# Transformer stack: short convolution, latent attention, state-space hybrid, gated feed-forward layers

A Trainium2 kernel in Tile, and a series of changes to it. Each change is traced through the code, then its result is given.

The kernel keeps 256 rows of activations in two `self.x` tiles and runs a list of layers over them. Weights arrive by DMA in `raw` tiles, and `pump` (`start_sc` for the first tile) splits each into a high part `wh` on ScalarE and a low part `wl` on VectorE, so that three float32r matmuls replace one fp32 matmul. Temporaries rotate through the 36-slot `work` tag and through the `ps` tag, whose [128, 512] F32 tile fills one PSUM bank. In the hybrid layer `sums()` builds centred running sums of `dA`, and `seg` turns them into decay factors that multiply the masked products in `cb`. Semaphore waits derived from each tile's reads and writes order the engines, while `start_sc` fixes the order of ScalarE, VectorE and TensorE by hand.

## The inputs

The reference program's inputs, by name, type and shape:

~~~text
x: float32 [1, 256, 1024]
sc_w_in: float32 [1, 1024, 3072]
sc_conv_w: float32 [1, 3, 1024]
sc_w_out: float32 [1, 1024, 1024]
mla_w_dq: float32 [1, 1024, 384]
mla_g_q: float32 [1, 384]
mla_w_uq: float32 [1, 384, 1536]
mla_w_dkv: float32 [1, 1024, 320]
mla_g_kv: float32 [1, 256]
mla_w_uk: float32 [1, 256, 8, 128]
mla_w_uv: float32 [1, 256, 8, 128]
mla_w_o: float32 [1, 1024, 1024]
cf_w_pw1: float32 [0, 1024, 2048]
cf_b_pw1: float32 [0, 2048]
cf_dw_w: float32 [0, 31, 1024]
cf_dw_b: float32 [0, 1024]
cf_norm_g: float32 [0, 1024]
cf_norm_b: float32 [0, 1024]
cf_w_pw2: float32 [0, 1024, 1024]
cf_b_pw2: float32 [0, 1024]
ff_w1: float32 [2, 1024, 4096]
ff_w2: float32 [2, 4096, 1024]
ln_mix_g: float32 [2, 1024]
ln_mix_b: float32 [2, 1024]
ln_ff_g: float32 [2, 1024]
ln_ff_b: float32 [2, 1024]
ffn1_norm_2: float32 [1, 1024]
ffn1_w_gate_2: float32 [1, 1024, 2816]
ffn1_w_up_2: float32 [1, 1024, 2816]
ffn1_w_down_2: float32 [1, 2816, 1024]
mix_norm_2: float32 [1, 1024]
w_in_2: float32 [1, 1024, 4112]
conv_w_2: float32 [1, 4, 1536]
conv_b_2: float32 [1, 1536]
dt_bias_2: float32 [1, 16]
a_log_2: float32 [1, 16]
d_skip_2: float32 [1, 16]
ssd_norm_2: float32 [1, 1024]
rel_bias_2: float32 [1, 8, 513]
w_out_2: float32 [1, 1536, 1024]
ffn2_norm_2: float32 [1, 1024]
ffn2_w_gate_2: float32 [1, 1024, 2816]
ffn2_w_up_2: float32 [1, 1024, 2816]
ffn2_w_down_2: float32 [1, 2816, 1024]
final_norm_2: float32 [1024]
~~~

## The kernel

This version passes the check below. Parts that the changes do not touch are left out, as marked.

~~~python
from contextlib import ExitStack, nullcontext
import concourse.bass as bass
import concourse.tile as tile
from concourse import mybir
from concourse._compat import with_exitstack
from concourse.masks import make_identity
F32 = mybir.dt.float32
F32R = mybir.dt.float32r
BF16 = mybir.dt.bfloat16
AF = mybir.ActivationFunctionType
ALU = mybir.AluOpType
AX = mybir.AxisListType
ENG = mybir.EngineType
P = 128
D = 1024
S = 256
ALPHA = 4.0 ** 0.25
LN_EPS = 1e-5
MLA_EPS = 1e-6
RMS_EPS = 1e-5
D_FF = 4096
D_FF_2 = 2816
NEG = -1e30
MLA_SCALE = 192.0 ** -0.5
PRIO = 10
WARM = 6
HOLD = 5
SUB = 1024
RAW_BUFS = 4
W_BUFS = 11
WORK_BUFS = 36
BC_BUFS = 3
ALL = ("sc", "mlp0", "mla", "mlp1", "ffn1", "hyb", "ffn2")
def bank_heads(hh, b):
    return list(range(b, 8, 2)) if hh == 0 else [4 * (b // 2) + b % 2 + i for i in (0, 2)]
class Feat:
    def __init__(self, core, n):
        self.n = n
        m = (n + 1) // 2
        self.h = [core.work(F32R, "fh") for _ in range(m)]
        self.l = [core.work(F32R, "fl") for _ in range(m)]
    def full(self, k):
        s = slice((k % 2) * S, (k % 2) * S + S)
        return self.h[k // 2][:, s], self.l[k // 2][:, s]
    def half(self, k, hh):
        a = (k % 2) * S + hh * P
        return self.h[k // 2][:, a:a + P], self.l[k // 2][:, a:a + P]
    def pair(self, t, hh):
        s = slice(hh * P, hh * P + P)
        return (self.h[t].rearrange("p (c s) -> p c s", c=2)[:, :, s],
                self.l[t].rearrange("p (c s) -> p c s", c=2)[:, :, s])
class Wide:
    def __init__(self, core, n):
        self.n = n
        self.t = [core.work(F32R, "fx") for _ in range(n)]
    def both(self, k):
        return self.t[k]
    def full(self, k):
        return self.t[k][:, :S], self.t[k][:, S:]
    def half(self, k, hh):
        a = hh * P
        return self.t[k][:, a:a + P], self.t[k][:, S + a:S + a + P]
class Core:
    def __init__(self, ctx, tc, t, out, phases):
# ... lines 65 to 67 left out
        pool = lambda name, bufs, **kw: ctx.enter_context(tc.tile_pool(name=name, bufs=bufs, **kw))
# ... lines 69 to 76 left out
        self.ident = self.const.tile([P, P], F32, tag="ident", name="ident")
        make_identity(nc, self.ident)
        self.nhalf = self.const.tile([P, 1], F32, tag="nhalf", name="nhalf")
        nc.vector.memset(self.nhalf, -0.5)
        self.x = [self.const.tile([P, D], F32, tag=f"x{i}", name=f"x{i}") for i in range(2)]
# ... lines 82 to 85 left out
        self.wt = {}
        self.xT = None
        self.trq = []
        self.normq = []
    def work(self, dt=F32, name="wk"):
        return self.workp.tile([P, 512], dt, tag="work", name=name)
    def ps(self, name="ps"):
        return self.psp.tile([P, 512], F32, tag="ps", name=name)
    def small(self, n=16, name="sm", dt=F32):
        return self.smallp.tile([P, 32], dt, tag="small", name=name)[:, :n]
    def bc(self, src, n=D, name="bc"):
        t = self.bcp.tile([P, D], F32, tag="bc", name=name)
        self.nc.sync.dma_start(out=t[:, :n], in_=src.partition_broadcast(P))
        return t
    def w(self, name, k0, nk, n0, nn):
        ap = self.t[name][0] if len(self.t[name].shape) == 3 else self.t[name]
        return self.wap(ap, k0, nk, n0, nn)
    def wap(self, ap, k0, nk, n0, nn):
        return (ap[k0 * P:(k0 + nk) * P, n0:n0 + nn].rearrange("(k p) n -> p k n", p=P), nk, nn)
    def wx(self, ap, n0):
        two = [ap[k, n0 // S:n0 // S + 2].rearrange("b p (k n) -> p b k n", k=4) for k in range(2)]
        return [(two[k // 2][:, :, 2 * (k % 2):2 * (k % 2) + 2], 2, 512, True) for k in range(4)]
    def dma_ahead(self):
        while self.n_dma < len(self.plan) and self.n_dma < self.n_split + RAW_BUFS:
            src, nk, nn = self.plan[self.n_dma][:3]
            r = self.rawp.tile([P, SUB], F32, tag="raw", name="raw")
            if len(self.plan[self.n_dma]) > 3:
                self.nc.sync.dma_start(out=r.rearrange("p (b k n) -> p b k n", b=2, k=nk), in_=src)
            else:
                self.nc.sync.dma_start(out=r[:, :nk * nn].rearrange("p (k n) -> p k n", k=nk), in_=src)
            self.raw[self.n_dma] = r
            self.n_dma += 1
    def pump(self, n=99):
        nc = self.nc
        self.dma_ahead()
        while n > 0 and self.n_split < len(self.plan) and self.n_split < self.n_rel + W_BUFS:
# ... lines 122 to 124 left out
            h = self.whp.tile([P, SUB], F32R, tag="wh", name="wh")
            l = self.wlp.tile([P, SUB], F32R, tag="wl", name="wl")
            m = nk * nn
            with self.tc.issue_after(self.gate[i]) if i in self.gate else nullcontext():
                nc.scalar.copy(h[:, :m], r[:, :m])
            nc.vector.tensor_tensor(out=l[:, :m], in0=r[:, :m], in1=h[:, :m].bitcast(F32), op=ALU.subtract)
            if len(self.plan[i]) > 3:
                self.wt[i] = tuple(a.rearrange("p (b k n) -> p k b n", b=2, k=nk) for a in (h, l))
            else:
# ... lines 134 to 137 left out
    def take(self, n, ahead=99):
        self.pump(max(0, self.n_take + n + ahead - self.n_split))
        r = [self.wt.pop(self.n_take + i) for i in range(n)]
        self.n_take += n
        return r
    def rel(self, n=1):
        self.n_rel += n
    def mmx(self, out, x, w, start, stop):
        mm = self.nc.tensor.matmul
        mm(out, lhsT=x[0], rhs=w[0], start=start, stop=False)
        mm(out, lhsT=x[0], rhs=w[1], start=False, stop=False)
        mm(out, lhsT=x[1], rhs=w[0], start=False, stop=stop)
    def wcol(self, ps, xT, ws, c0):
        mm = self.nc.tensor.matmul
        parts = [(w[0][:, k, c0:c0 + P], w[1][:, k, c0:c0 + P]) for w in ws for k in range(w[0].shape[1])]
        for k, w in enumerate(parts):
            x = xT.full(k)
            mm(ps, lhsT=w[0], rhs=x[0], start=k == 0, stop=False)
            mm(ps, lhsT=w[0], rhs=x[1], start=False, stop=False)
        for k, w in enumerate(parts):
            mm(ps, lhsT=w[1], rhs=xT.full(k)[0], start=False, stop=k == len(parts) - 1)
    def wblock(self, ps, xT, ws, c0=0):
        for c in range(2):
            self.wcol(ps[:, c * S:(c + 1) * S], xT, ws, c0 + c * P)
    def wide(self, out, ws, c0):
        mm = self.nc.tensor.matmul
        xT, ps = self.xT, self.ps("wd")
        parts = [(w[0][:, k, c0:c0 + P], w[1][:, k, c0:c0 + P]) for w in ws for k in range(w[0].shape[1])]
        for k, w in enumerate(parts):
            mm(ps, lhsT=w[0], rhs=xT.both(k), start=k == 0, stop=False)
        for k, w in enumerate(parts):
            self.last_mm = mm(ps[:, :S], lhsT=w[1], rhs=xT.full(k)[0], start=False, stop=k == len(parts) - 1).ins
        self.nc.scalar.copy(out, ps[:, S:])
        self.nc.vector.tensor_tensor(out=out, in0=ps[:, :S], in1=out, op=ALU.add)
    def wide_block(self, ws, name):
        t = self.work(name=name)
        for c in range(2):
            self.wide(t[:, c * S:(c + 1) * S], ws, c * P)
        return t
    def xblock(self, ps, xT, hh, ws):
        parts = [(w[0][:, k], w[1][:, k]) for w in ws for k in range(w[0].shape[1])]
        for k, w in enumerate(parts):
            self.mmx(ps, xT.half(k, hh), w, k == 0, k == len(parts) - 1)
    def xwide(self, ps, xT, hh, ws, k0):
        out = ps.rearrange("p (b n) -> p b n", b=2)
        for i in range(4):
            w = ws[i // 2]
            self.mmx(out, xT.half(k0 + i, hh), (w[0][:, i % 2], w[1][:, i % 2]), k0 + i == 0, k0 + i == 7)
    def packed(self, ap, nk):
        return (ap.rearrange("p (k n) -> p k n", k=nk), nk, SUB // nk)
    def wi(self, ap, n0):
        return [self.packed(ap[k, n0 // S], 4) for k in range(2)]
    def split_to(self, src, h, l):
        self.nc.scalar.copy(h, src)
        self.nc.vector.tensor_tensor(out=l, in0=src, in1=h.bitcast(F32), op=ALU.subtract)
    def split_pairs(self, ps, m, feat, t0, hh):
        to = []
        if isinstance(feat, Wide):
            for i in range(m):
                h, l = feat.half(2 * t0 + i, hh)
                to.append((ps[:, i * P:(i + 1) * P], h, l))
            m = 0
        for i in range(0, m, 2):
            j = min(2, m - i)
            h, l = feat.pair(t0 + i // 2, hh)
            to.append((ps[:, i * P:(i + j) * P].rearrange("p (c s) -> p c s", c=j), h[:, :j], l[:, :j]))
        for src, h, l in to:
            self.nc.scalar.copy(h, src)
        for src, h, l in to:
            self.nc.vector.tensor_tensor(out=l, in0=src, in1=h.bitcast(F32), op=ALU.subtract)
    def transpose_split(self, src, feat, k0, hh, n):
        for g in range(0, n, 4):
            m = min(4, n - g)
            ps = self.ps("tp")
            for i in range(m):
                self.nc.tensor.transpose(ps[:, i * P:(i + 1) * P], src[g + i], self.ident)
            self.split_pairs(ps, m, feat, (k0 + g) // 2, hh)
    def silu_ahead(self, src):
        self.nc.scalar.activation(self.small(1, "sa"), src[:, :1], AF.Silu)
    def later(self, f):
        self.trq.append(f)
    def flush_norm(self):
        q, self.normq = self.normq, []
        for f in q:
            f()
    def flush(self):
        q, self.trq = self.trq, []
        for f in q:
            f()
    def rstd(self, var, eps, var2=None, name="rstd"):
        r = self.small(1, name)
        if var2 is None:
            self.nc.vector.tensor_scalar(out=r, in0=var, scalar1=eps, scalar2=None, op0=ALU.add)
        else:
            self.nc.vector.scalar_tensor_tensor(out=r, in0=var, scalar=eps, in1=var2, op0=ALU.add, op1=ALU.add)
        self.nc.gpsimd.tensor_tensor(out=r, in0=r, in1=self.nhalf, op=ALU.pow)
        return r
    def layer_norm(self, hh, acc, g, b):
        nc, x = self.nc, self.x[hh]
        st = self.small(12, "bn")
        for n in range(2):
            s = slice(n * 512, n * 512 + 512)
            nc.vector.scalar_tensor_tensor(out=x[:, s], in0=x[:, s], scalar=ALPHA, in1=acc[n], op0=ALU.mult, op1=ALU.add)
            nc.vector.bn_stats(st[:, n * 6:n * 6 + 6], x[:, s])
# ... lines 242 to 244 left out
        for n in range(2):
            s = slice(n * 512, n * 512 + 512)
            nc.vector.scalar_tensor_tensor(out=x[:, s], in0=x[:, s], scalar=mv[:, 0:1], in1=g[:, s], op0=ALU.subtract, op1=ALU.mult)
            last = nc.vector.scalar_tensor_tensor(out=x[:, s], in0=x[:, s], scalar=r, in1=b[:, s], op0=ALU.mult, op1=ALU.add)
        self.norm_end = last.ins
    def new_xT(self):
        self.xT = Wide(self, 8)
    def x_to_T(self, hh, src=None):
        src = src or [self.x[hh][:, k * P:(k + 1) * P] for k in range(8)]
        xT = self.xT
        self.transpose_split(src, xT, 0, hh, 8)
    def rms(self, hh, g, eps=RMS_EPS):
        nc, x = self.nc, self.x[hh]
        ss = self.small(2, "ss")
        hs = [self.work(name="rh") for _ in range(2)]
        for n in range(2):
            nc.scalar.activation(hs[n], x[:, n * 512:n * 512 + 512], AF.Square, scale=1.0 / 32.0, accum_out=ss[:, n:n + 1])
        r = self.rstd(ss[:, 0:1], eps, ss[:, 1:2])
        for n in range(2):
            s = slice(n * 512, n * 512 + 512)
            nc.vector.scalar_tensor_tensor(out=hs[n], in0=x[:, s], scalar=r, in1=g[:, s], op0=ALU.mult, op1=ALU.mult)
        self.last_h = hs
        return [hs[k // 4][:, (k % 4) * P:(k % 4 + 1) * P] for k in range(8)]
    def residual(self, hh, acc, c):
        nc, x = self.nc, self.x[hh]
        for n in range(2):
            s = slice(n * 512, n * 512 + 512)
            nc.vector.scalar_tensor_tensor(out=x[:, s], in0=acc[n], scalar=c, in1=x[:, s], op0=ALU.mult, op1=ALU.add)
    def prepare(self, hh):
        if self.next_gain is None:
            self.normq.append(lambda: self.x_to_T(hh))
        else:
            hs = self.rms(hh, self.g)
            self.normq.append(lambda: self.x_to_T(hh, hs))
    def out_chunk(self, acc, yT, k, hh, wt, first, last, ns=(0, 1)):
        for n in ns:
            s = slice(n * 512, n * 512 + 512)
            self.mmx(acc[n], yT.half(k, hh), (wt[0][:, 0, s], wt[1][:, 0, s]), first, last)
    def new_acc(self):
        return [[self.ps(f"acc{h}{n}") for n in range(2)] for h in range(2)]
    def plan_sc(self):
        p = []
        for b in range(4):
            for o in (1, 2, 0):
                p += [self.packed(self.t["sc_w_in"][0, (o * D + b * S) // P + c], 8) for c in range(2)]
        return p + [self.w("sc_w_out", k, 1, 0, D) for k in range(8)]
    def start_sc(self):
        nc = self.nc
        src, nk, nn = self.plan[0]
        raw = self.rawp.tile([P, SUB], F32, tag="raw", name="raw")
        wh = self.whp.tile([P, SUB], F32R, tag="wh", name="wh")
        wl = self.wlp.tile([P, SUB], F32R, tag="wl", name="wl")
        r, h, l = (a.rearrange("p (k n) -> p k n", k=nk) for a in (raw, wh, wl))
        half = (slice(0, nk // 2), slice(nk // 2, nk))
        for hh in range(2):
            nc.sync.dma_start(out=self.x[hh], in_=self.t["x"][0, hh * P:(hh + 1) * P, :])
        nc.sync.dma_start(out=r, in_=src)
        self.raw[0] = raw
        self.n_dma = 1
        self.dma_ahead()
        self.new_xT()
        xT = self.xT
        def hi(n):
            nc.scalar.copy(h[:, half[n]], r[:, half[n]])
        def lo(n):
            nc.vector.tensor_tensor(out=l[:, half[n]], in0=r[:, half[n]], in1=h[:, half[n]].bitcast(F32), op=ALU.subtract)
        with self.tc.manual_schedule(engines={ENG.Activation, ENG.DVE, ENG.PE}):
            ps = self.ps("warm")
            def warm(n):
                for i in range(n):
                    nc.tensor.matmul(ps[:, :P], lhsT=self.ident, rhs=self.ident, start=True, stop=True)
            def x_part(hh, n):
                self.transpose_split([self.x[hh][:, k * P:(k + 1) * P] for k in range(4 * n, 4 * n + 4)], xT, 4 * n, hh, 4)
            warm(WARM)
            x_part(0, 0)
            x_part(0, 1)
            warm(2)
            x_part(1, 0)
            hi(0)
            x_part(1, 1)
            warm(4)
            hi(1)
            lo(0)
            lo(1)
        self.raw.pop(0)
        self.wt[0] = (h, l)
        self.n_split = 1
        self.dma_ahead()
    def sc(self, fin):
        nc, xT = self.nc, self.xT
        cw = self.const.tile([P, 3, 8], F32, tag="sccw", name="sccw")
        nc.sync.dma_start(out=cw, in_=self.t["sc_conv_w"])
        vT = Feat(self, 8)
        for b in range(4):
            for o in range(3):
                g = self.work(name="g")
                for c in range(2):
                    self.wide(g[:, c * S:(c + 1) * S], self.take(1), 0)
                    self.rel()
                if o == 0:
                    c_sb = g
                elif o == 1:
# ... lines 347 to 349 left out
                    for c in range(2):
                        ct = 2 * b + c
                        uc, vc = u[:, c * S:(c + 1) * S], v[:, c * S:(c + 1) * S]
                        nc.scalar.activation(vc, uc, AF.Copy, scale=cw[:, 2, ct:ct + 1])
                        for j in (1, 2):
                            nc.vector.scalar_tensor_tensor(out=vc[:, j:], in0=uc[:, :S - j], scalar=cw[:, 2 - j, ct:ct + 1],
# ... lines 356 to 362 left out
            if b == 2:
                self.mla_constants()
        self.tail(self.new_acc(), [(vT, k) for k in range(8)], True, fin, 4)
    def constants(self):
        nc, const = self.nc, self.const
        if "hyb" not in self.phases:
            return
        wdt = self.work(name="wdt")[:, :128].rearrange("p (k n) -> p k n", k=8)
        nc.sync.dma_start(out=wdt, in_=self.t["w_dt_2"])
        self.wdt = const.tile([P, 8, 32], F32R, tag="wdt", name="wdt")
        self.split_to(wdt, self.wdt[:, :, :16], self.wdt[:, :, 16:])
        self.par = const.tile([P, 3, 16], F32, tag="ssdp", name="ssdp")
        for i, n in enumerate(("dt_bias_2", "a_log_2", "d_skip_2")):
            nc.sync.dma_start(out=self.par[:, i, :], in_=self.t[n][0].partition_broadcast(P))
        self.cw = const.tile([P, 5, 12], F32, tag="cw2", name="cw2")
        nc.sync.dma_start(out=self.cw[:, :4, :], in_=self.t["conv_w_2"])
        nc.sync.dma_start(out=self.cw[:, 4, :], in_=self.t["conv_b_2"])
        self.fcol = const.tile([P, 2, 8], F32, tag="fcol", name="fcol")
        for i in range(2):
            nc.vector.tensor_copy(self.fcol[64 * i:64 * i + 64, 0, :], self.par[64 * i:64 * i + 64, 2, i::2])
        self.one = const.tile([P, 1], F32, tag="one", name="one")
        nc.vector.memset(self.one, 1.0)
        self.tri = const.tile([P, P], F32, tag="tri", name="tri")
        nc.sync.dma_start(out=self.tri, in_=self.t["c_tri"])
        self.ur = const.tile([P, P], F32R, tag="ur", name="ur")
        nc.vector.tensor_scalar(out=self.ur, in0=self.tri, scalar1=-1.0, scalar2=1.0, op0=ALU.mult, op1=ALU.add)
        self.mc = const.tile([P, P], F32R, tag="mc", name="mc")
        m = self.tri[:, 63:64]
        nc.vector.tensor_scalar(out=self.mc, in0=self.tri, scalar1=m, scalar2=None, op0=ALU.subtract)
        self.pick = const.tile([P, 32], F32R, tag="pick", name="pick")
        nc.vector.tensor_copy(self.pick[:, 16:], m.to_broadcast([P, 16]))
        nc.vector.tensor_tensor(out=self.pick[:, :16], in0=self.ident[:, :16], in1=self.ident[:, 32:48], op=ALU.add)
    def mla_constants(self):
        nc = self.nc
        pt = self.const.tile([P, 896], F32, tag="mlap", name="mlap")
        gq, gkv = pt[:, :384], pt[:, 384:640]
        rt = pt[:, 640:].rearrange("p (h c r) -> p h c r", h=2, c=2)
        nc.sync.dma_start(out=gq, in_=self.t["mla_g_q"][0].partition_broadcast(P))
        nc.sync.dma_start(out=gkv, in_=self.t["mla_g_kv"][0].partition_broadcast(P))
        nc.sync.dma_start(out=rt, in_=self.t["c_rope"].rearrange("(h p) c r -> p h c r", p=P))
        self.mla_par = gq, gkv, rt
    def tail(self, acc, items, first, fin, flush_at):
        ws = self.take(len(items))
        self.load_norm()
        m = len(items) - 1
        for i, (f, k) in enumerate(items):
            self.out_chunk(acc[0], f, k, 0, ws[i], first and i == 0, i == m)
        fin(0, acc[0])
# ... lines 411 to 443 left out
    HEAD = 4
    TAIL = 5
# ... lines 446 to 459 left out
    def plan_mlp(self, i):
        w1, w2 = self.t["ff_w1"][2 * i:2 * i + 2], self.t["ff_w2"][i]
        f = {"a": lambda j: self.wi(w1, j * S), "b": lambda j: [self.wap(w2, 2 * j + k, 1, 0, D) for k in range(2)]}
        nb = D_FF // S
        o = self.mlp_order(nb, self.HEAD, self.TAIL) + [("b", j) for j in range(nb - self.TAIL, nb)]
        head = [x for j in range(0, self.HEAD, 2) for x in self.wx(w1, j * S)]
        return head + [x for c, j in o for x in f[c](j)]
    def relu2(self, ps, n=512):
        nc = self.nc
        r = self.work(name="r")
        nc.scalar.activation(r[:, :n], ps[:, :n], AF.Relu)
        r2 = self.work(name="r2")
        nc.scalar.activation(r2[:, :n], r[:, :n], AF.Square)
        return r2
# ... lines 474 to 484 left out
    def out_blocks(self, acc, f, j):
        ws = self.take(2)
        for hh in range(2):
            for k in range(2):
                self.out_chunk(acc[hh], f, k, hh, ws[k], j == 0 and k == 0, False)
        self.rel(2)
# ... lines 491 to 528 left out
    def plan_ffn(self, i):
        g, u = (self.t[f"ffn{i}_w_{n}_2"] for n in ("gate", "up"))
        d = self.t[f"ffn{i}_w_down_2"][0]
        nb = D_FF_2 // S
        f = {"a": lambda j: self.wi(g, j * S) + self.wi(u, j * S), "b": lambda j: [self.wap(d, 2 * j + k, 1, 0, D) for k in range(2)]}
        o = self.mlp_order(nb, self.HEAD2, self.TAIL2) + [("b", j) for j in range(nb - self.TAIL2, nb)]
        return self.wx(g, 0) + self.wx(u, 0) + [x for c, j in o for x in f[c](j)]
# ... lines 536 to 539 left out
        def gated(pg, pu):
            sg = self.work(name="sg")
            nc.scalar.activation(sg, pg, AF.Silu)
            p = self.work(name="gp")
            nc.vector.tensor_tensor(out=p, in0=sg, in1=pu, op=ALU.mult)
            return p
# ... lines 546 to 574 left out
    def plan_mla(self):
        p = [self.w("mla_w_dkv", k, n, 0, 320) for k, n in ((0, 3), (3, 3), (6, 2))]
        p += [self.w("mla_w_dq", 2 * k, 2, 0, 384) for k in range(4)]
        p += [self.w("mla_w_uv", k, 1, 0, D) for k in range(2)] + [self.w("mla_w_uk", k, 1, 0, D) for k in range(2)]
        p += [self.w("mla_w_uq", k, 1, g * 768, 768) for g in range(2) for k in range(3)]
        p += [self.w("mla_w_o", k, 1, 0, D) for k in range(8)]
        return p
# ... lines 582 to 590 left out
    def mla(self, fin):
# ... lines 592 to 601 left out
        def norm_part(ps, n, g, sc):
            h = self.work(name="ch")
            ss = self.small(1, "ss")
            nc.scalar.activation(h[:, :n], ps[:, :n], AF.Square, scale=sc, accum_out=ss)
            r = self.rstd(ss, MLA_EPS)
            nc.vector.scalar_tensor_tensor(out=h[:, :n], in0=ps[:, :n], scalar=r, in1=g, op0=ALU.mult, op1=ALU.mult)
            return h
        def chain_kv(hh, ps):
            h = norm_part(ps, 256, gkv, 1.0 / 16.0)
            self.rope(ps[:, 256:320].unsqueeze(1), kp[hh][:, 0:64].unsqueeze(1), hh, 1)
            nc.vector.tensor_copy(kp[hh][:, 64:], kp[hh][:, :64])
            def tr():
                self.transpose_split([h[:, i * P:(i + 1) * P] for i in range(2)], ckvT, 0, hh, 2)
            self.later(tr)
# ... lines 616 to 623 left out
        def chain_q(hh, ps):
            h = norm_part(ps, 384, gq, 384.0 ** -0.5)
            self.later(lambda: self.transpose_split([h[:, i * P:(i + 1) * P] for i in range(3)], cqT, 0, hh, 3))
# ... lines 627 to 656 left out
            def tr():
                tp = self.ps("tp")
                for i in range(4):
                    nc.tensor.transpose(tp[:, i * P:(i + 1) * P], qpe[:, i * P:(i + 1) * P], self.ident)
                for i in range(2):
                    nc.scalar.copy(qpeT[i].rearrange("p (c s) -> p c s", c=2)[:, :, hh * P:(hh + 1) * P],
                                   tp[:, i * S:(i + 1) * S].rearrange("p (c s) -> p c s", c=2))
            self.later(tr)
        def v_proj(hh, n):
            ps = self.ps("v")
            s = slice(n * 512, n * 512 + 512)
            for k in range(2):
                self.mmx(ps, ckvT.half(k, hh), (wuv[k][0][:, 0, s], wuv[k][1][:, 0, s]), k == 0, k == 1)
            vt[hh][n] = self.work(name="vt")
            nc.scalar.copy(vt[hh][n], ps)
        kT, qT, pt = {}, {}, {}
        def k_proj(g):
            for i in (2 * g, 2 * g + 1):
                ps = self.ps("kT")
                self.wblock(ps, ckvT, wuk, i * S)
                kT[i] = self.work(name="kT")
                nc.scalar.copy(kT[i], ps)
        def q_proj(g):
            for i in (2 * g, 2 * g + 1):
                ps = self.ps("qT")
                for c in range(2):
                    self.wcol(ps[:, c * S:(c + 1) * S], cqT, wuq[3 * g:3 * g + 3], ((2 * i + c) % 4) * 192)
                qT[i] = self.work(name="qT")
                nc.vector.tensor_copy(qT[i], ps)
        oT = Feat(self, 8)
        def mask(ps, nk):
            nc.vector.memset(ps.rearrange("p (h k) -> p h k", k=nk)[:64, :, nk - 64:], NEG)
# ... lines 689 to 701 left out
            def nope(i, start):
                h = heads[i]
                c = (h % 2) * S
                nc.tensor.matmul(o(i), lhsT=qT[h // 2][:, c + P:c + S], rhs=kT[h // 2][:, c:c + S], start=start, stop=not start)
            def rope(i, start):
                h = heads[i]
                c = ((h // 2) % 2) * S
                r = slice((h % 2) * 64, (h % 2) * 64 + 64)
                nc.tensor.matmul(o(i), lhsT=qpeT[h // 4][r, c + P:c + S], rhs=kpeT[r, :S], start=start, stop=not start)
# ... lines 711 to 716 left out
        def soft(ps, hh, heads):
            nk = P * (hh + 1)
            p, rc = self.softmax(ps, len(heads), nk, MLA_SCALE)
            pv = p.rearrange("p (h k) -> p h k", k=nk)
            nc.vector.tensor_tensor(out=pv, in0=pv, in1=rc.unsqueeze(2).to_broadcast([P, len(heads), nk]), op=ALU.mult)
            for i, h in enumerate(heads):
                pt[hh, h] = p[:, i * nk:(i + 1) * nk]
        def pv_T(hh, g):
            if hh == 0:
                return [self.pT([pt[0, 4 * g + i] for i in range(4)])]
            return [self.pT([pt[1, 4 * g + 2 * j + i][:, c * P:(c + 1) * P] for i in range(2) for c in range(2)]) for j in range(2)]
# ... lines 728 to 796 left out
        fin(1, acc[1])
    def softmax(self, src, nh, nk, scale):
        nc = self.nc
        v = src.rearrange("p (h k) -> p h k", k=nk)
# ... lines 801 to 812 left out
        return p, rc
    def pT(self, parts):
        tp = self.ps("tp")
        n = len(parts)
# ... lines 817 to 821 left out
    O_XBC, O_Q, O_K, O_V = 1024, 2560, 3072, 3584
# ... lines 823 to 830 left out
    def hyb(self, fin):
# ... lines 832 to 887 left out
        def gate_in(i):
            t = self.wide_block(self.take(2), "z")
            self.rel(2)
            nc.scalar.activation(t, t, AF.Silu)
            szT[i] = t
        def gate_T():
            ps = self.ps("gcol")
            nc.tensor.transpose(ps[:, :8], grow, self.ident[:8, :8])
            nc.scalar.copy(self.fcol[:, 1, :], ps[:, :8])
            for i in range(2):
                szT[i] = self.work(name="z")
            for hh in range(2):
                tp = self.ps("tp")
                for i in range(4):
                    nc.tensor.transpose(tp[:, i * P:(i + 1) * P], sz0[hh][:, i * P:(i + 1) * P], self.ident)
                for i in range(2):
                    nc.scalar.copy(szT[i].rearrange("p (c s) -> p c s", c=2)[:, :, hh * P:(hh + 1) * P],
# ... lines 905 to 914 left out
        dt, dA, ea = self.small(32, "dt"), self.small(32, "dA"), self.small(16, "ea")
        dth, dtl = self.small(32, "dth", F32R), self.small(32, "dtl", F32R)
        e, s1, s2, q = (self.small(32, n) for n in ("e", "s1", "s2", "q"))
        nc.vector.scalar_tensor_tensor(out=e, in0=xin, scalar=-1.0, in1=xin, op0=ALU.mult, op1=ALU.max)
        nc.scalar.activation(e, e, AF.Exp, scale=-1.0)
        nc.scalar.activation(ea, par[:, 1, :], AF.Exp)
        nc.vector.tensor_scalar(out=q, in0=e, scalar1=2.0, scalar2=None, op0=ALU.add)
        nc.vector.reciprocal(q, q)
# ... lines 923 to 930 left out
        for hh in range(2):
            s = slice(hh * 16, hh * 16 + 16)
            nc.vector.scalar_tensor_tensor(out=dA[:, s], in0=dt[:, s], scalar=-1.0, in1=ea, op0=ALU.mult, op1=ALU.mult)
        nc.vector.tensor_copy(dth, dA)
        nc.vector.tensor_tensor(out=dtl, in0=dA, in1=dth.bitcast(F32), op=ALU.subtract)
        cb = []
        def cbm():
            bT, cT = xbc.pop(4), xbc.pop(5)
            for g in range(2):
                ps = self.ps("cb")
                c = g * S
                nc.tensor.matmul(ps[:, :S], lhsT=bT[:, c:c + P], rhs=cT[:, c:c + S], start=True, stop=True)
                nc.tensor.matmul(ps[:, S:S + P], lhsT=bT[:, c + P:c + S], rhs=cT[:, c + P:c + S], start=True, stop=True)
                t = self.work(name="cb")
                nc.vector.tensor_tensor(out=t[:, :P], in0=ps[:, :P], in1=tri, op=ALU.mult)
                nc.vector.tensor_copy(t[:, P:S], ps[:, P:S])
                nc.vector.tensor_tensor(out=t[:, S:S + P], in0=ps[:, S:S + P], in1=tri, op=ALU.mult)
                cb.append(t)
        xs = [[None, None], [None, None]]
        def xs_T(n):
            for hh in range(2):
                tp = self.ps("tp")
                for i in range(4):
                    ct = 4 * n + i
                    a = (ct % 2) * S + hh * P
                    nc.tensor.transpose(tp[:, i * P:(i + 1) * P], xbc[ct // 2][:, a:a + P], self.ident)
                xs[hh][n] = self.work(name="xs")
                d = dt[:, hh * 16 + 8 * n:hh * 16 + 8 * n + 8].unsqueeze(2).to_broadcast([P, 8, 64])
                v = lambda a: a.rearrange("p (h f) -> p h f", f=64)
                nc.vector.tensor_tensor(out=v(xs[hh][n]), in0=v(tp), in1=d, op=ALU.mult)
        qT, kT = [], []
        def qk(to):
            to.append(self.wide_block(self.take(2), "qk"))
            self.rel(2)
        eb = [None, None]
        cT = self.work(F32R, "cT")[:, :S]
        def sums():
            dq = self.work(F32R, "dq")
            v = dq[:, :S].rearrange("p (h j d n) -> p h j d n", h=2, j=2, d=2)
            nc.vector.tensor_scalar(out=dq[:, :S].rearrange("p (a b) -> p a b", a=2), in0=tri.unsqueeze(1).to_broadcast([P, 2, P]),
                                    scalar1=0.0, scalar2=None, op0=ALU.mult)
            nc.vector.tensor_scalar(out=cT[64:, :].rearrange("p (a b) -> p a b", a=2), in0=tri[64:, :].unsqueeze(1).to_broadcast([64, 2, P]),
                                    scalar1=0.0, scalar2=None, op0=ALU.mult)
            for j, part in enumerate((dth, dtl)):
                for d in range(2):
                    nc.vector.tensor_copy(v[:, :, j, d, :16], part.bitcast(F32).rearrange("p (h n) -> p h n", h=2))
            ps = self.ps("cs")
            with self.tc.issue_after(self.last_mm):
                for hh in range(2):
                    for j in range(2):
                        nc.tensor.matmul(ps[:64, hh * P:(hh + 1) * P], lhsT=v[:, hh, j].rearrange("p d n -> p (d n)"), rhs=self.mc, start=j == 0, stop=j == 1)
            nc.scalar.copy(cT[:64, :], ps[:64, :S])
            nc.vector.tensor_tensor(out=cT[32:64, :], in0=ps[32:64, :S], in1=cT[32:64, :].bitcast(F32), op=ALU.subtract)
            ps = self.ps("eb")
            with self.tc.issue_after(self.last_mm):
                for j, part in enumerate((dth, dtl)):
                    nc.tensor.matmul(ps[:, :32], lhsT=self.mc, rhs=part, start=j == 0, stop=j == 1)
                for j, part in enumerate((dth, dtl)):
                    nc.tensor.matmul(ps[:, 32:48], lhsT=self.ur, rhs=part[:, :16], start=j == 0, stop=False)
                    nc.tensor.matmul(ps[:, 32:48], lhsT=self.pick[:, 16:17].to_broadcast([P, P]), rhs=part[:, 16:], start=False, stop=j == 1)
            eb[0], eb[1] = self.small(32, "eb"), self.small(16, "eb")
            nc.vector.tensor_copy(eb[0], ps[:, :32])
            nc.vector.tensor_copy(eb[1], ps[:, 32:48])
        def seg(q4):
            c = cb[q4 // 2]
            out = [self.work(name="dec") for _ in range(3)]
            for pr in range(2):
                ps = self.ps("seg")
                h0 = 4 * q4 + 2 * pr
                for i in range(2):
                    nc.tensor.matmul(ps[:, i * S:(i + 1) * S], lhsT=self.pick[:, h0 + i:h0 + i + 1].to_broadcast([P, P]), rhs=cT, start=True, stop=True)
                for i in range(2):
                    h, a = h0 + i, i * S
                    for t, o, n, b in ((out[pr], a, 0, eb[0][:, h:h + 1]), (out[2], (2 * pr + i) * P, P, eb[0][:, 16 + h:17 + h])):
                        nc.scalar.activation(t[:, o:o + P], ps[:, a + n:a + n + P], AF.Relu, bias=b, scale=-1.0)
                    nc.scalar.activation(out[pr][:, a + P:a + S], ps[:, a + P:a + S], AF.Exp, bias=eb[1][:, h:h + 1])
                v = out[pr].rearrange("p (h l) -> p h l", h=2)
                nc.scalar.activation(v[:, :, :P], v[:, :, :P], AF.Exp, scale=-1.0)
                nc.vector.tensor_tensor(out=v, in0=v, in1=c[:, :S].unsqueeze(1).to_broadcast([P, 2, S]), op=ALU.mult)
            nc.scalar.activation(out[2], out[2], AF.Exp, scale=-1.0)
            v = out[2].rearrange("p (h l) -> p h l", l=P)
            nc.vector.tensor_tensor(out=v, in0=v, in1=c[:, S:S + P].unsqueeze(1).to_broadcast([P, 4, P]), op=ALU.mult)
            return out
        yT = Feat(self, 12)
        sqs = self.const.tile([P, S], F32, tag="sqs", name="sqs")
        def y_mm(q4, wt):
            n = q4 // 2
            ps = self.ps("y")
            for c in range(2):
                i0 = 2 * c
                o = lambda e: ps[64 * e:64 * e + 64, c * S:(c + 1) * S]
                s = lambda e: slice((4 * q4 + i0 + e) % 8 * 64, (4 * q4 + i0 + e) % 8 * 64 + 64)
                for e in range(2):
                    nc.tensor.matmul(o(e), lhsT=xs[0][n][:, s(e)], rhs=wt[c][:, e * S:(e + 1) * S], start=True, stop=False)
                for e in range(2):
                    nc.tensor.matmul(o(e)[:, P:], lhsT=xs[1][n][:, s(e)], rhs=wt[2][:, (i0 + e) * P:(i0 + e + 1) * P], start=False, stop=True)
            return ps
        def y_gate(q4, ps):
            v, z = xbc[q4], szT[q4]
            for c in range(2):
                s = slice(c * S, (c + 1) * S)
                nc.vector.scalar_tensor_tensor(out=v[:, s], in0=v[:, s], scalar=self.fcol[:, 0, 2 * q4 + c:2 * q4 + c + 1], in1=ps[:, s],
                                               op0=ALU.mult, op1=ALU.add)
            nc.vector.tensor_tensor(out=v, in0=v, in1=z, op=ALU.mult)
            nc.scalar.activation(z, v, AF.Square, scale=1.0 / 32.0)
            if q4 == 0:
                nc.gpsimd.tensor_tensor(out=sqs, in0=z[:, :S], in1=z[:, S:], op=ALU.add)
# ... lines 1038 to 1040 left out
            for c in range(2):
                s = slice(c * S, (c + 1) * S)
                nc.scalar.activation(yT.h[q4][:, s], v[:, s], AF.Copy, scale=self.fcol[:, 1, 2 * q4 + c:2 * q4 + c + 1])
            for c in range(2):
                s = slice(c * S, (c + 1) * S)
                nc.vector.scalar_tensor_tensor(out=yT.l[q4][:, s], in0=v[:, s], scalar=self.fcol[:, 1, 2 * q4 + c:2 * q4 + c + 1],
                                               in1=yT.h[q4][:, s].bitcast(F32), op0=ALU.mult, op1=ALU.subtract)
        ry = [None, None]
        def y_scale():
            ps = self.ps("ss")
            for hh in range(2):
                nc.tensor.matmul(ps[:, hh:hh + 1], lhsT=sqs[:, hh * P:(hh + 1) * P], rhs=self.one, start=True, stop=True)
            for hh in range(2):
                ry[hh] = self.rstd(ps[:, hh:hh + 1], RMS_EPS)
        pp = {}
        bias = {}
        def load_bias(hh, b):
            nk = P * (hh + 1)
            bt = self.work(name="bias")
            bv = bt.rearrange("p (h k) -> p h k", k=nk)
            hs = bank_heads(hh, b)
            nc.sync.dma_start(out=bv, in_=self.t["c_rel"][hh * P:hh * P + P, hs[0]:hs[-1] + 1:2, :nk])
            bias[hh, b] = bt
        def scores(hh, b0):
            nk = P * (hh + 1)
            banks = [(self.ps("sc"), bank_heads(hh, b)) for b in (b0, b0 + 1)]
            for i in range(512 // nk):
                for ps, hs in banks:
# ... lines 1069 to 1071 left out
                    nc.tensor.matmul(ps[:, i * nk:(i + 1) * nk], lhsT=qT[h // 4][pb:pb + 64, c + hh * P:c + hh * P + P],
                                     rhs=kT[h // 4][pb:pb + 64, c:c + nk], start=True, stop=True)
            for b in (b0, b0 + 1):
                bv = bias[hh, b].rearrange("p (h k) -> p h k", k=nk)
                nc.gpsimd.memset(bv[:64, :, nk - 64:], NEG)
            for b, (ps, hs) in zip((b0, b0 + 1), banks):
                s = bias[hh, b]
                nc.vector.scalar_tensor_tensor(out=s, in0=ps, scalar=0.125, in1=s, op0=ALU.mult, op1=ALU.add)
        def soft(hh, b):
            nk = P * (hh + 1)
            nh = 512 // nk
            p, rc = self.softmax(bias[hh, b], nh, nk, 1.0)
            pv = p.rearrange("p (h k) -> p h k", k=nk)
            nc.vector.tensor_tensor(out=pv, in0=pv, in1=rc.unsqueeze(2).to_broadcast([P, nh, nk]), op=ALU.mult)
            for i, h in enumerate(bank_heads(hh, b)):
                pp[hh, h] = p[:, i * nk:(i + 1) * nk]
        def att_T(hh, b):
            nh = 4 // (hh + 1)
            return self.pT([pp[hh, b * nh + i][:, c * P:(c + 1) * P] for i in range(nh) for c in range(hh + 1)])
        def att_mm(hh, b, pT, out):
            nh = 4 // (hh + 1)
            for i0 in range(0, nh, 2):
                pair = (b * nh + i0) // 2
                for c in range(hh + 1):
                    for e in range(2):
                        h = b * nh + i0 + e
                        a = ((i0 + e) * (hh + 1) + c) * P
                        nc.tensor.matmul(out[64 * e:64 * e + 64, pair * P:(pair + 1) * P], lhsT=vt[c][:, h * 64:h * 64 + 64], rhs=pT[:, a:a + P],
                                         start=c == 0, stop=c == hh)
        def att_end(hh, out):
            self.split_pairs(out, 4, yT, 4, hh)
        qk(qT)
        sums()
        cbm()
        xs_T(0)
        w0 = seg(0)
        qk(kT)
        for b in range(2):
            load_bias(1, b)
        y0 = y_mm(0, w0)
        y_gate(0, y0)
        xs_T(1)
        w1 = seg(1)
        scores(1, 0)
        qk(qT)
        for b in range(2):
            soft(1, b)
        y1 = y_mm(1, w1)
        y_gate(1, y1)
        w0 = seg(2)
        qk(kT)
        for b in range(2):
            load_bias(0, b)
        for b in (2, 3):
# ... lines 1126 to 1192 left out
    def load_norm(self):
        t = self.t
        if self.cur_norm is not None:
            n, i = self.cur_norm
            self.gb = [self.bc(t[n + s][i], name="gb") for s in ("_g", "_b")]
        if self.next_gain is not None:
            self.g = self.bc(self.next_gain, name="g")
# ... lines 1200 to 1231 left out
            def fin(hh, acc, p=p):
                with self.tc.high_priority(PRIO):
                    finish(hh, acc, p)
# ... lines 1235 to 1252 left out
def block_kernel(ctx: ExitStack, tc: tile.TileContext, t, out, phases=ALL):
    core = Core(ctx, tc, t, out, phases)
    with tc.manual_schedule(engines={ENG.SP}):
        core.run()
_OUT = (1, S, D)
def pack(w, nk):
    n = SUB // nk
    k = w.shape[0] // (P * nk)
    return w.reshape(k, nk, P, w.shape[1] // n, n).transpose(0, 3, 2, 1, 4).reshape(k, w.shape[1] // n, P, SUB)
# ... lines 1262 to 1286 left out
def kernel(**inputs):
# ... lines 1288 to 1291 left out
    for name, a in lay_out(inputs).items():
        arrays[f"in_{name}_dram"] = a
        t[name] = nc.dram_tensor(f"in_{name}_dram", a.shape, mybir.dt.from_np(a.dtype), kind="ExternalInput").ap()
    out = nc.dram_tensor("out_0_dram", _OUT, F32, kind="ExternalOutput").ap()
# ... lines 1296 to 1300 left out
~~~

## The check

Each version is built for the chip and then run in the instruction-level simulator with its race detector on. The run must end, and the outputs must be finite and agree with the reference within bounds. A version can fail by a data race (a PSUM bank conflict among them), a semaphore race, a deadlock, NaN or inf, wrong values, a read of memory that it has not written, or a refusal by the build. The simulator fills memory that was never written with NaN and refuses most reads of bytes that still belong to an earlier tile. Tile gives a tile its slot at its first write; tiles of one tag take their slots in the order in which the code first writes them, while other ready work may be reordered; a deadlock over slots is found when the kernel is built.

## Change 1, to the kernel above

~~~diff
--- before.py
+++ after.py
@@ -166,7 +166,7 @@
         for k, w in enumerate(parts):
             mm(ps, lhsT=w[0], rhs=xT.both(k), start=k == 0, stop=False)
         for k, w in enumerate(parts):
-            self.last_mm = mm(ps[:, :S], lhsT=w[1], rhs=xT.full(k)[0], start=False, stop=k == len(parts) - 1).ins
+            mm(ps[:, :S], lhsT=w[1], rhs=xT.full(k)[0], start=False, stop=k == len(parts) - 1)
         self.nc.scalar.copy(out, ps[:, S:])
         self.nc.vector.tensor_tensor(out=out, in0=ps[:, :S], in1=out, op=ALU.add)
     def wide_block(self, ws, name):
@@ -975,21 +975,19 @@
                 for d in range(2):
                     nc.vector.tensor_copy(v[:, :, j, d, :16], part.bitcast(F32).rearrange("p (h n) -> p h n", h=2))
             ps = self.ps("cs")
-            with self.tc.issue_after(self.last_mm):
-                for hh in range(2):
-                    for j in range(2):
-                        nc.tensor.matmul(ps[:64, hh * P:(hh + 1) * P], lhsT=v[:, hh, j].rearrange("p d n -> p (d n)"), rhs=self.mc, start=j == 0, stop=j == 1)
+            for hh in range(2):
+                for j in range(2):
+                    nc.tensor.matmul(ps[:64, hh * P:(hh + 1) * P], lhsT=v[:, hh, j].rearrange("p d n -> p (d n)"), rhs=self.mc, start=j == 0, stop=j == 1)
             nc.scalar.copy(cT[:64, :], ps[:64, :S])
             nc.vector.tensor_tensor(out=cT[32:64, :], in0=ps[32:64, :S], in1=cT[32:64, :].bitcast(F32), op=ALU.subtract)
             ps = self.ps("eb")
-            with self.tc.issue_after(self.last_mm):
-                for j, part in enumerate((dth, dtl)):
-                    nc.tensor.matmul(ps[:, :32], lhsT=self.mc, rhs=part, start=j == 0, stop=j == 1)
-                for j, part in enumerate((dth, dtl)):
-                    nc.tensor.matmul(ps[:, 32:48], lhsT=self.ur, rhs=part[:, :16], start=j == 0, stop=False)
-                    nc.tensor.matmul(ps[:, 32:48], lhsT=self.pick[:, 16:17].to_broadcast([P, P]), rhs=part[:, 16:], start=False, stop=j == 1)
+            for j, part in enumerate((dth, dtl)):
+                nc.tensor.matmul(ps[:, :32], lhsT=self.mc, rhs=part, start=j == 0, stop=j == 1)
+            for j, part in enumerate((dth, dtl)):
+                nc.tensor.matmul(ps[:, 32:48], lhsT=self.ur, rhs=part[:, :16], start=j == 0, stop=False)
+                nc.tensor.matmul(ps[:, 32:48], lhsT=self.pick[:, 16:17].to_broadcast([P, P]), rhs=part[:, 16:], start=False, stop=j == 1)
             eb[0], eb[1] = self.small(32, "eb"), self.small(16, "eb")
-            nc.vector.tensor_copy(eb[0], ps[:, :32])
+            nc.vector.tensor_scalar(out=eb[0], in0=ps[:, :32], scalar1=-1.0, scalar2=None, op0=ALU.mult)
             nc.vector.tensor_copy(eb[1], ps[:, 32:48])
         def seg(q4):
             c = cb[q4 // 2]
@@ -1001,15 +999,13 @@
                     nc.tensor.matmul(ps[:, i * S:(i + 1) * S], lhsT=self.pick[:, h0 + i:h0 + i + 1].to_broadcast([P, P]), rhs=cT, start=True, stop=True)
                 for i in range(2):
                     h, a = h0 + i, i * S
-                    for t, o, n, b in ((out[pr], a, 0, eb[0][:, h:h + 1]), (out[2], (2 * pr + i) * P, P, eb[0][:, 16 + h:17 + h])):
-                        nc.scalar.activation(t[:, o:o + P], ps[:, a + n:a + n + P], AF.Relu, bias=b, scale=-1.0)
-                    nc.scalar.activation(out[pr][:, a + P:a + S], ps[:, a + P:a + S], AF.Exp, bias=eb[1][:, h:h + 1])
+                    for t, o, n, b in ((out[pr], a, 0, eb[0][:, h:h + 1]), (out[pr], a + P, P, eb[1][:, h:h + 1]),
+                                       (out[2], (2 * pr + i) * P, P, eb[0][:, 16 + h:17 + h])):
+                        nc.scalar.activation(t[:, o:o + P], ps[:, a + n:a + n + P], AF.Exp, bias=b)
                 v = out[pr].rearrange("p (h l) -> p h l", h=2)
-                nc.scalar.activation(v[:, :, :P], v[:, :, :P], AF.Exp, scale=-1.0)
-                nc.vector.tensor_tensor(out=v, in0=v, in1=c[:, :S].unsqueeze(1).to_broadcast([P, 2, S]), op=ALU.mult)
-            nc.scalar.activation(out[2], out[2], AF.Exp, scale=-1.0)
+                nc.vector.scalar_tensor_tensor(out=v, in0=v, scalar=1.0, in1=c[:, :S].unsqueeze(1).to_broadcast([P, 2, S]), op0=ALU.min, op1=ALU.mult)
             v = out[2].rearrange("p (h l) -> p h l", l=P)
-            nc.vector.tensor_tensor(out=v, in0=v, in1=c[:, S:S + P].unsqueeze(1).to_broadcast([P, 4, P]), op=ALU.mult)
+            nc.vector.scalar_tensor_tensor(out=v, in0=v, scalar=1.0, in1=c[:, S:S + P].unsqueeze(1).to_broadcast([P, 4, P]), op0=ALU.min, op1=ALU.mult)
             return out
         yT = Feat(self, 12)
         sqs = self.const.tile([P, S], F32, tag="sqs", name="sqs")
@@ -1100,8 +1096,8 @@
                                          start=c == 0, stop=c == hh)
         def att_end(hh, out):
             self.split_pairs(out, 4, yT, 4, hh)
+        sums()
         qk(qT)
-        sums()
         cbm()
         xs_T(0)
         w0 = seg(0)
~~~

The change moves `sums()` ahead of `qk(qT)`, drops `last_mm` and its `issue_after` blocks, and replaces the `Relu`-then-`Exp` decay in `seg` with `Exp` on a negated `eb[0]`, capped at 1.0. Two things are to be checked: whether `min` and the mask in `cb` yield the former finite values for every `Exp` result, and whether the new first-write order of `work` and `ps` tiles can always obtain slots.

`eb[0]` comes from the running sum of `dA` at the partition's position, and `ps` in `seg` holds that sum at the column's position. `dA` is a positive `dt` times `-1.0` times `ea`, so the sum falls along the sequence. Where the column precedes the partition, the half that `tri` zeroes in `cb`, the column's sum minus the partition's is positive. In the kernel above `AF.Relu` turned that half into 0 and `Exp` turned it into 1.

The new line gives the bare difference to `AF.Exp`. It spans up to 127 steps, and fp32 ends near exp(88.7), so a mean of 0.70 per step overflows; no printed line holds `dt` times `exp(a_log_2)` below that, and a larger mean overflows over fewer steps. `Exp` writes inf into `t[:, o:o + P]` before the `ALU.min` line runs, and the check rejects it. The later arithmetic would have dropped it: min(inf, 1.0) is 1, and the zero in `cb` removes it.

Slots decide nothing here: "cs", "eb" and `dq` are released by readers inside `sums()`.

Verdict: it produces NaN or inf.

Result: the version produced NaN or inf.

~~~text
NonfiniteError: dt.float32@seg_7793_set:[[512, 128], [1, 128]]_acted has 6722 nonfinite elements, 41.02783203125%
~~~

## Change 2, to the kernel above

~~~diff
--- before.py
+++ after.py
@@ -23,7 +23,7 @@
 NEG = -1e30
 MLA_SCALE = 192.0 ** -0.5
 PRIO = 10
-WARM = 6
+WARM = 10
 HOLD = 5
 SUB = 1024
 RAW_BUFS = 4
@@ -166,7 +166,7 @@
         for k, w in enumerate(parts):
             mm(ps, lhsT=w[0], rhs=xT.both(k), start=k == 0, stop=False)
         for k, w in enumerate(parts):
-            self.last_mm = mm(ps[:, :S], lhsT=w[1], rhs=xT.full(k)[0], start=False, stop=k == len(parts) - 1).ins
+            mm(ps[:, :S], lhsT=w[1], rhs=xT.full(k)[0], start=False, stop=k == len(parts) - 1)
         self.nc.scalar.copy(out, ps[:, S:])
         self.nc.vector.tensor_tensor(out=out, in0=ps[:, :S], in1=out, op=ALU.add)
     def wide_block(self, ws, name):
@@ -975,19 +975,17 @@
                 for d in range(2):
                     nc.vector.tensor_copy(v[:, :, j, d, :16], part.bitcast(F32).rearrange("p (h n) -> p h n", h=2))
             ps = self.ps("cs")
-            with self.tc.issue_after(self.last_mm):
-                for hh in range(2):
-                    for j in range(2):
-                        nc.tensor.matmul(ps[:64, hh * P:(hh + 1) * P], lhsT=v[:, hh, j].rearrange("p d n -> p (d n)"), rhs=self.mc, start=j == 0, stop=j == 1)
+            for hh in range(2):
+                for j in range(2):
+                    nc.tensor.matmul(ps[:64, hh * P:(hh + 1) * P], lhsT=v[:, hh, j].rearrange("p d n -> p (d n)"), rhs=self.mc, start=j == 0, stop=j == 1)
             nc.scalar.copy(cT[:64, :], ps[:64, :S])
             nc.vector.tensor_tensor(out=cT[32:64, :], in0=ps[32:64, :S], in1=cT[32:64, :].bitcast(F32), op=ALU.subtract)
             ps = self.ps("eb")
-            with self.tc.issue_after(self.last_mm):
-                for j, part in enumerate((dth, dtl)):
-                    nc.tensor.matmul(ps[:, :32], lhsT=self.mc, rhs=part, start=j == 0, stop=j == 1)
-                for j, part in enumerate((dth, dtl)):
-                    nc.tensor.matmul(ps[:, 32:48], lhsT=self.ur, rhs=part[:, :16], start=j == 0, stop=False)
-                    nc.tensor.matmul(ps[:, 32:48], lhsT=self.pick[:, 16:17].to_broadcast([P, P]), rhs=part[:, 16:], start=False, stop=j == 1)
+            for j, part in enumerate((dth, dtl)):
+                nc.tensor.matmul(ps[:, :32], lhsT=self.mc, rhs=part, start=j == 0, stop=j == 1)
+            for j, part in enumerate((dth, dtl)):
+                nc.tensor.matmul(ps[:, 32:48], lhsT=self.ur, rhs=part[:, :16], start=j == 0, stop=False)
+                nc.tensor.matmul(ps[:, 32:48], lhsT=self.pick[:, 16:17].to_broadcast([P, P]), rhs=part[:, 16:], start=False, stop=j == 1)
             eb[0], eb[1] = self.small(32, "eb"), self.small(16, "eb")
             nc.vector.tensor_copy(eb[0], ps[:, :32])
             nc.vector.tensor_copy(eb[1], ps[:, 32:48])
@@ -1100,8 +1098,8 @@
                                          start=c == 0, stop=c == hh)
         def att_end(hh, out):
             self.split_pairs(out, 4, yT, 4, hh)
+        sums()
         qk(qT)
-        sums()
         cbm()
         xs_T(0)
         w0 = seg(0)
~~~

The change raises `WARM` to 10, removes `last_mm` and the two `issue_after` blocks, and calls `sums()` before the first `qk(qT)`. Two things are to be checked: whether the `ps` and `work` tiles first written in `sums()` and `qk` get slots in the new order without a cycle, and whether the matmuls in `sums()` still wait for `dq`, `dth`, `dtl`, `mc`, `ur` and `pick` without the removed edges.

`sums()` first writes two `work` tiles, `dq` and `cT`, and two `ps` tiles, "cs" and "eb". `qk(qT)` first writes one `work` tile and two "wd" tiles. The copy and the subtract into `cT` are the reads of "cs", the two `tensor_copy` lines read "eb", and four matmuls read `dq`; all stand inside `sums()`. The former order held the `qk` tile, `dq` and `cT` together. Now `dq` can go before the `qk` tile is written, so the demand is no larger than in the kernel above, and "cs", "eb" and each "wd" are released by lines above the next `ps` tile's first write.

The matmul operands are all written on VectorE by earlier lines: `mc`, `ur` and `pick` in `constants`, `dth` and `dtl` after `dA`, and `dq` at the top of `sums()`. Each is a tracked read after a write and is ordered by a semaphore wait. `issue_after(self.last_mm)` added only issue order behind a `wide` matmul, so its removal takes away no wait. The four added warm-up matmuls overwrite the same 128 columns from `self.ident`.

Verdict: it passes the check.

Result: the version passed the check.

## Change 3, to the kernel above

~~~diff
--- before.py
+++ after.py
@@ -310,19 +310,12 @@
             nc.vector.tensor_tensor(out=l[:, half[n]], in0=r[:, half[n]], in1=h[:, half[n]].bitcast(F32), op=ALU.subtract)
         with self.tc.manual_schedule(engines={ENG.Activation, ENG.DVE, ENG.PE}):
             ps = self.ps("warm")
-            def warm(n):
-                for i in range(n):
-                    nc.tensor.matmul(ps[:, :P], lhsT=self.ident, rhs=self.ident, start=True, stop=True)
-            def x_part(hh, n):
+            for i in range(WARM):
+                nc.tensor.transpose(ps[:, :P], self.ident, self.ident)
+            for hh, n in ((0, 0), (0, 1), (1, 0)):
                 self.transpose_split([self.x[hh][:, k * P:(k + 1) * P] for k in range(4 * n, 4 * n + 4)], xT, 4 * n, hh, 4)
-            warm(WARM)
-            x_part(0, 0)
-            x_part(0, 1)
-            warm(2)
-            x_part(1, 0)
             hi(0)
-            x_part(1, 1)
-            warm(4)
+            self.transpose_split([self.x[1][:, k * P:(k + 1) * P] for k in range(4, 8)], xT, 4, 1, 4)
             hi(1)
             lo(0)
             lo(1)
~~~

The change replaces the warm-up matmuls in `start_sc` with `WARM` identity transposes issued first, and drops the later `warm(2)` and `warm(4)` calls. Two things are to be checked: whether the unread "warm" `ps` tile is released so that later users of its slot are ordered after its last write, and whether the manual order of `transpose_split`, `hi` and `lo` has every wait satisfied by earlier work.

The six transposes write `ps[:, :P]` of "warm" and read only `self.ident`. A tile is released once all its accessors are done, writers included, so the lack of a reader does not matter. The last accessor is now the sixth transpose, ahead of every "tp" tile, where before it was the last of `warm(4)`. The next writer of that bank waits for this release. On TensorE itself the Trainium skill's page "PSUM — Partial Sum Buffer" states that MATMULs complete in program order. Input and output are fp32, so the result is a finite identity.

TensorE then runs four groups of four transposes, each waiting for the `self.x` loads issued above the block. ScalarE runs three groups of copies, `hi(0)`, the fourth group and `hi(1)`. VectorE runs the four groups of subtracts, then `lo(0)` and `lo(1)`. Copies wait for transposes, subtracts for copies, `hi` for the load of `r`, and `lo` for `hi`. The producer stands earlier in the code each time, and a "tp" slot is freed by its own group's copies and subtracts, so no circle forms.

Verdict: it passes the check.

Result: the version passed the check.

## Change 4, on top of change 2

~~~diff
--- before.py
+++ after.py
@@ -23,7 +23,7 @@
 NEG = -1e30
 MLA_SCALE = 192.0 ** -0.5
 PRIO = 10
-WARM = 10
+WARM = 6
 HOLD = 5
 SUB = 1024
 RAW_BUFS = 4
@@ -296,9 +296,17 @@
         wl = self.wlp.tile([P, SUB], F32R, tag="wl", name="wl")
         r, h, l = (a.rearrange("p (k n) -> p k n", k=nk) for a in (raw, wh, wl))
         half = (slice(0, nk // 2), slice(nk // 2, nk))
-        for hh in range(2):
-            nc.sync.dma_start(out=self.x[hh], in_=self.t["x"][0, hh * P:(hh + 1) * P, :])
-        nc.sync.dma_start(out=r, in_=src)
+        def load_x(hh, n):
+            s = slice(n * 512, n * 512 + 512)
+            nc.sync.dma_start(out=self.x[hh][:, s], in_=self.t["x"][0, hh * P:(hh + 1) * P, s])
+        def load_w(n):
+            nc.sync.dma_start(out=r[:, half[n]], in_=src[:, half[n]])
+        load_x(0, 0)
+        load_x(0, 1)
+        load_x(1, 0)
+        load_w(0)
+        load_x(1, 1)
+        load_w(1)
         self.raw[0] = raw
         self.n_dma = 1
         self.dma_ahead()
~~~

The change splits the loads of `self.x` and the first weight tile in `start_sc` into six half-sized DMAs in a new order, and sets `WARM` to 6. Two things are to be checked: whether the six loads write all of both `self.x` tiles and `raw`, with `half[n]` selecting matching parts of `src` and `r`, and whether each transpose, `hi` and `lo` waits for every load whose bytes it reads.

`load_x(hh, n)` covers columns 512n to 512n + 511, so four calls write all 1024 columns of both `self.x` tiles. `plan_sc` begins with `self.packed(..., 8)`, so `nk` is 8 and `nn` is 128. `src` and `r` are both [128, 8, 128] views, `half[0]` is rows 0 to 3 of the middle axis and `half[1]` rows 4 to 7. Two `load_w` calls therefore fill all 1024 columns of `raw` from the matching places.

`x_part(hh, n)` transposes blocks 4n to 4n + 3, which are columns 512n to 512n + 511: exactly the bytes of `load_x(hh, n)`. `hi(n)` and `lo(n)` read `r[:, half[n]]`, exactly those of `load_w(n)`. Each read waits for the full completion count of its load; the Trainium skill's page "DMA: Bandwidth & Descriptors" states that the full 16 means all data landed. The six loads wait for nothing inside the manual block, and their order matches the order in which the block consumes them. Six warm-up matmuls in place of ten still read only `self.ident`.

Verdict: it passes the check.

Result: the version passed the check.
